# A change to a kernel

A Trainium2 kernel in Tile. Each change is traced through the code before it is run; then its result is given, and at the end why.

## The inputs

From the reference program:

~~~python
D_MODEL = 2048
BATCH = 1
SEQ = 256
DEPTH = 1
MEM_LEN = 256
DA_HEADS = 4
DA_HEAD_DIM = 128
DA_V_DIM = 2 * DA_HEAD_DIM
RET_HEADS = 4
RET_QK_DIM = 128
RET_V_DIM = 256
MIX_WIDTH = DA_HEADS * DA_V_DIM + RET_HEADS * RET_V_DIM
COL_SIZES = (
    DA_HEADS * 2 * DA_HEAD_DIM,
    DA_HEADS * 2 * DA_HEAD_DIM,
    DA_HEADS * DA_V_DIM,
    RET_HEADS * RET_QK_DIM,
    RET_HEADS * RET_QK_DIM,
    RET_HEADS * RET_V_DIM,
    RET_HEADS * RET_V_DIM,
)
IN_COLS = sum(COL_SIZES)
XATTN_HEADS = 4
XATTN_HEAD_DIM = D_MODEL // XATTN_HEADS
D_FF = ((8 * D_MODEL + 3 * 256 - 1) // (3 * 256)) * 256
BLOCK = 128
CHUNK = 128
NORM_EPS = 1e-6
NEG_INF = -1e30
D_MIX = D_MODEL
GM_WIDTH = D_MIX // 2
LRU_WIDTH = D_MIX - GM_WIDTH
GM_HEADS = 8
GM_HEAD_DIM = GM_WIDTH // GM_HEADS
LRU_HEADS = 8
LRU_BLOCK = LRU_WIDTH // LRU_HEADS
LRU_CONV = 4
LRU_C = 8.0
FFN_MULT = 3
D_FF_2 = FFN_MULT * D_MODEL
FFN_CONV = 3
IN_COLS_2 = 2 * GM_WIDTH + 2 * LRU_WIDTH
RMS_EPS = 1e-6
def setup_inputs(seed=0):
    out = dict(first_inputs(seed))
    for name, value in second_inputs(seed + 1).items():
        if name != "x":
            out[name + "_2"] = value
    return out
def setup_inputs(seed=0):
    import zlib
    import numpy as np
    out = dict(_drawn_inputs(seed))
    spreads = {}
    factors = {'lambda_q1': 5.186,
     'da_subln_g': 4.008,
     'norm_x_g': 8.0,
     'norm_mem_g': 8.0,
     'norm_ffn_g': 3.709,
     'gm_v_g_2': 3.795,
     'gm_v_b_2': 21.742,
     'lru_ba_2': 26.86,
     'lru_bx_2': 8.0,
     'ffn_conv_b_2': 4.709}
    for name, (base, spread) in spreads.items():
        noise = np.random.default_rng([zlib.crc32(name.encode()), seed]).standard_normal(out[name].shape)
        drawn = base * np.exp(spread * noise) if base else spread * noise
        out[name] = __import__('jax').numpy.asarray(drawn.astype(out[name].dtype))
    for name, factor in factors.items():
        out[name] = (out[name] * factor).astype(out[name].dtype)
    return out
~~~

## The kernel

This version passes the check below. Parts that the changes do not touch are left out, as marked.

~~~python
import math
from contextlib import ExitStack
import concourse.bass as bass
import concourse.tile as tile
from concourse import mybir
from concourse._compat import with_exitstack
F32 = mybir.dt.float32
F32R = mybir.dt.float32r
I32 = mybir.dt.int32
AF = mybir.ActivationFunctionType
ALU = mybir.AluOpType
AX = mybir.AxisListType
PSUM = bass.MemoryType.PSUM
P = 128
S = 256
D = 2048
KT = D // P
EPS = 1e-6
LN_EPS = 1e-5
LOOKAHEAD = 4
TAIL = 5
_COLS = [
    ("norm_mix_g", 16), ("norm_x_g", 16), ("norm_mem_g", 16), ("norm_ffn_g", 16),
    ("norm_f_g", 16), ("norm1_g_2", 16), ("norm2_g_2", 16), ("final_g_2", 16),
    ("da_subln_g", 2), ("lru_conv_w_2", 32), ("lru_conv_b_2", 8), ("lru_ba_2", 8),
    ("lru_bx_2", 8), ("lru_lambda_2", 8), ("gm_out_g_2", 8), ("lru_out_g_2", 8),
    ("ffn_conv_w_2", 288), ("ffn_conv_b_2", 96),
# ... lines 28 to 30 left out
_OFF = {}
_n = 0
for _name, _w in _COLS:
    _OFF[_name] = _n
    _n += _w
NPAR = _n
@with_exitstack
def tile_kernel(ctx, tc, x, xT, mem, memT, par, alibi, rdecay, ident_d, bc_rows, gm_wsT,
                lru_wa, lru_wx, w_in_f, w_in_t, w_o, w_xq, w_xk, w_xv, w_xo, w_gate, w_up, w_down,
                w_in2_f, w_in2_t, w_out2, w_up2, w_down2, out):
    nc = tc.nc
    V, A, T, G = nc.vector, nc.scalar, nc.tensor, nc.gpsimd
    cpool = ctx.enter_context(tc.tile_pool(name="cpool", bufs=1))
    wraw = ctx.enter_context(tc.tile_pool(name="wraw", bufs=3))
    whi = ctx.enter_context(tc.tile_pool(name="whi", bufs=5))
    wlo = ctx.enter_context(tc.tile_pool(name="wlo", bufs=5))
    tpool = ctx.enter_context(tc.tile_pool(name="tpool", bufs=58))
    spool = ctx.enter_context(tc.tile_pool(name="spool", bufs=8))
    psg = ctx.enter_context(tc.tile_pool(name="psg", bufs=2, space=PSUM))
    pss = ctx.enter_context(tc.tile_pool(name="pss", bufs=4, space=PSUM))
    cnt = [0]
    def nm(s):
        cnt[0] += 1
        return f"{s}_{cnt[0]}"
    def ft():
        return tpool.tile([P, 2, S], F32, tag="t", name=nm("f"))
    def rt():
        return tpool.tile([P, 2, S], F32R, tag="t", name=nm("r"))
    def flat(f):
        return f.rearrange("p a b -> p (a b)")
    class Pair:
        def __init__(self, joined):
            self.t = [rt(), rt()]
            self.joined = joined
        def hi(self, k):
            return self.t[k][:, 0, :] if self.joined else self.t[0][:, k, :]
        def lo(self, k):
            return self.t[k][:, 1, :] if self.joined else self.t[1][:, k, :]
        def both(self, k):
            return flat(self.t[k])
        def fill(self, src, gcols=None):
            if gcols is None and not self.joined:
                split(self.t[0], self.t[1], src)
            else:
                for k in range(2):
                    split(self.hi(k), self.lo(k), src[:, k, :], None if gcols is None else gcols[k])
            return self
    def st(n=2):
        return spool.tile([P, 8], F32, tag="s", name=nm("s"), bufs=32)[:, :n]
    def sps():
        return pss.tile([P, 512], F32, tag="p", name=nm("pp"))
    pr = cpool.tile([P, NPAR], F32, name="pr")
    xt = cpool.tile([P, 2, D], F32, name="xt")
    ident = cpool.tile([P, P], F32, name="ident")
    ones = cpool.tile([P, P], F32, name="ones")
    nc.sync.dma_start(out=pr[:, 0:16], in_=par[:, 0:16])
    mhalf = cpool.tile([P, 2], F32, name="mhalf")
# ... lines 88 to 90 left out
    def col(name, i=0):
        o = _OFF[name] + i
        return pr[:, o:o + 1]
    def cols(name, i, n):
        o = _OFF[name] + i
        return pr[:, o:o + n]
    def split(hi, lo, src, gcol=None):
        if gcol is None:
            A.copy(hi, src)
            V.tensor_tensor(lo, src, hi.bitcast(F32), ALU.subtract)
        else:
            A.activation(hi, src, AF.Identity, scale=gcol)
            V.scalar_tensor_tensor(lo, src, gcol, hi.bitcast(F32), ALU.mult, ALU.subtract)
    def xpose_split(src, c, gcols=None, joined=False):
        pt = sps().rearrange("p (k s) -> p k s", k=2)
        for k in range(2):
            for t in range(2):
                T.transpose(pt[:, k, t * P:(t + 1) * P], src[t][:, c + k * P:c + (k + 1) * P], ident)
        return Pair(joined).fill(pt, gcols)
    def mm3(out, lh, rh, start, stop):
        T.matmul(out, lhsT=lh[0], rhs=rh[0], start=start, stop=False)
        T.matmul(out, lhsT=lh[0], rhs=rh[1], start=False, stop=False)
        T.matmul(out, lhsT=lh[1], rhs=rh[0], start=False, stop=stop)
    def rsqrt(v, n):
        y = st(n)
        G.tensor_tensor(y, v, mhalf[:, :n], ALU.pow)
        return y
    class Sq:
        def __init__(self, pieces):
            self.n = pieces
            self.acc = spool.tile([P, 2, 8], F32, tag="sq", name=nm("sq"), bufs=8)[:, :, :pieces]
        def add(self, t, i, ap):
            junk = spool.tile([P, 512], F32, tag="junk", name=nm("junk"), bufs=1)[:, :ap.shape[-1]]
            A.activation(junk, ap, AF.Square, accum_out=self.acc[:, t, i:i + 1])
        def mean(self, n):
            v = st()
            V.tensor_reduce(v, self.acc, AX.X, ALU.add)
            return v
        def rstd(self, n, eps=EPS):
            v = self.mean(n)
            V.tensor_scalar(v, v, 1.0 / n, eps, ALU.mult, ALU.add)
            return rsqrt(v, 2)
    def rows(c):
        d = flat(ft())[:, 0:S]
        for t in range(2):
            V.tensor_scalar(d[:, t * P:(t + 1) * P], ident, c[:, t:t + 1], None, ALU.mult)
        ps = sps()
        T.matmul(ps[:, 0:S], lhsT=ones, rhs=d, start=True, stop=True)
        r = spool.tile([P, S], F32, tag="rows", name=nm("rows"), bufs=3)
        A.copy(r, ps[:, 0:S])
        return r
    def bc2(r):
        return r.unsqueeze(1).to_broadcast([P, 2, S])
    seq = [(w_in_f, 0, u) for u in range(2)]
    for i in range(2):
        seq += [(w_in_f, g, u) for g in (2 * i, 2 * i + 1, 4 + 2 * i, 5 + 2 * i) for u in range(2)
                if g > 0]
        seq += [(w_in_t, i, u) for u in range(4)]
    seq += [(w_in_f, g, u) for g in range(8, 12) for u in range(2)]
    seq += [(w_in_t, g, u) for g in range(2, 6) for u in range(4)]
    seq += [(w_o, g, u) for g in range(4) for u in range(4)]
    seq += [(w_xk, g, u) for g in range(8) for u in range(2)]
    seq += [(w_xv, g, u) for g in range(4) for u in range(4)]
    seq += [(w_xq, g, u) for g in range(8) for u in range(2)]
    seq += [(w_xo, g, u) for g in range(4) for u in range(4)]
    for g0, g1 in [(0, 6), (6, 11)]:
        seq += [(w, g, u) for g in range(g0, g1) for w in (w_gate, w_up) for u in range(4)]
        seq += [(w_down, g, u) for g in range(4) for u in range(g0, g1)]
    seq += [(w_in2_t, 2 + g, u) for g in range(2) for u in range(4)]
    seq += [(w_in2_f, 4 + g, u) for g in range(4) for u in range(2)]
    seq += [(w_in2_f, g, u) for g in range(4) for u in range(2)]
    seq += [(w_in2_t, g, u) for g in range(2) for u in range(4)]
    seq += [(w_out2, g, u) for g in range(4) for u in range(4)]
    for i in range(2):
        seq += [(w_up2, g + o, u) for g in range(12 * i, 12 * i + 12) for o in (0, 24) for u in range(2)]
        seq += [(w_down2, g, u) for g in range(4) for u in range(6 * i, 6 * i + 6)]
    feed = []
    pos = [0, 0]
    raws, last = [], [None]
    def fetch():
        w, g, u = seq[pos[0]]
        raw = wraw.tile([P, 2048], F32, tag="w", name=nm("w"))
        n = 2 if pos[0] == 0 else 1
        for i in range(n):
            c = slice(2048 // n * i, 2048 // n * (i + 1))
            last[0] = nc.sync.dma_start(out=raw[:, c], in_=w[g, u][:, c])
        raws.append(raw)
        pos[0] += 1
    def push():
        w, g, u = seq[pos[1] // 2]
        h = pos[1] % 2
        if not raws:
            fetch()
        r = raws[0][:, 1024 * h:1024 * h + 1024]
        if h == 1:
            raws.pop(0)
        pos[1] += 1
        if pos[1] > 2 * len(seq) - TAIL:
            hi, lo = [flat(rt()) for _ in range(2)], [flat(rt()) for _ in range(2)]
            for k in range(2):
                split(hi[k], lo[k], r[:, 512 * k:512 * k + 512])
        else:
            hi = whi.tile([P, 1024], F32R, tag="h", name=nm("wh"))
            lo = wlo.tile([P, 1024], F32R, tag="l", name=nm("wl"))
            split(hi, lo, r)
        feed.append((w, g, u, h, hi, lo))
    def half(w, g, u, h, n):
        while pos[1] < 2 * len(seq) and len(feed) < 1 + LOOKAHEAD:
            push()
        w_, g_, u_, h_, hi, lo = feed.pop(0)
        assert w_ is w and (g_, u_, h_) == (g, u, h)
        if isinstance(hi, list):
            return hi, lo
        hi, lo = [t.rearrange("p (k n) -> p k n", n=n) for t in (hi, lo)]
        return [hi[:, k, :] for k in range(1024 // n)], [lo[:, k, :] for k in range(1024 // n)]
    bg = []
    def tick():
        for g in list(bg):
            try:
                next(g)
            except StopIteration:
                bg.remove(g)
    def spawn(gen, delay=0):
        def late():
            for _ in range(delay):
                yield
            yield from gen
        bg.append(late())
    def need(lst, i):
        while lst[i] is None:
            assert bg
            tick()
        return lst[i]
    def gemm_fm(wap, g, acts):
        ps = psg.tile([P, 2, 512], F32, tag="g", name=nm("pg"))
        nu = len(acts) // 4
        for u in range(nu):
            for h in range(2):
                hi, lo = half(wap, g, u, h, 256)
                ops = [need(acts, 4 * u + 2 * h + k // 2) for k in range(4)]
                begin, end = u == 0 and h == 0, u == nu - 1 and h == 1
                def full(m, k, stop):
                    T.matmul(ps[:, m, :], lhsT=hi[k][:, m * P:(m + 1) * P], rhs=ops[k].both(k % 2),
                             start=begin and k == 0, stop=stop, skip_group_check=True)
                def low(m, k):
                    T.matmul(ps[:, m, S:], lhsT=lo[k][:, m * P:(m + 1) * P], rhs=ops[k].hi(k % 2),
                             start=False, stop=False, skip_group_check=True)
                for m in range(2):
                    wide_first = begin or (m == 0 and not end)
                    if wide_first:
                        for k in range(4):
                            full(m, k, False)
                    for k in range(4):
                        low(m, k)
                    if not wide_first:
                        for k in range(4):
                            full(m, k, end and k == 3)
                tick()
        return ps
    def gemm_tm(wap, g, acts, k0=0, ps=None, tail=0):
        if ps is None:
            ps = psg.tile([P, 2, 512], F32, tag="g", name=nm("pg"))
            ps = [ps[:, 0, :], ps[:, 1, :]]
        nu = len(acts) // 2
        later = []
        for u in range(nu):
            for h in range(2):
                hi, lo = half(wap, g, k0 + u, h, 512)
                a = need(acts, 2 * u + h)
                def part(t, u=u, h=h, hi=hi, lo=lo, a=a):
                    tsl = slice(t * P, (t + 1) * P)
                    for k in range(2):
                        mm3(ps[t], (a.hi(k)[:, tsl], a.lo(k)[:, tsl]), (hi[k], lo[k]),
                            u == 0 and h == 0 and k == 0, u == nu - 1 and h == 1 and k == 1)
                part(0)
                if 2 * u + h < 2 * nu - tail:
                    part(1)
                else:
                    later.append(part)
                tick()
        if tail:
            return lambda: [f(1) for f in later]
        return ps
    def evac_fm(ps, r):
        f = ft()
        A.copy(f, ps[:, :, S:])
        V.tensor_tensor(f, ps[:, :, 0:S], f, ALU.add)
        V.tensor_tensor(f, f, bc2(need(r, 0)), ALU.mult)
        return f
    def evac_tm(ps, c, func=AF.Identity):
        res = []
        for t in range(2):
            f = flat(ft())
            A.activation(f, ps[t], func, scale=need(c, 0)[:, t:t + 1])
            res.append(f)
        return res
    def evac_split(ps, c):
        res = []
        for t in range(2):
            hi, lo = flat(rt()), flat(rt())
            split(hi, lo, ps[t], need(c, 0)[:, t:t + 1])
            res.append((hi, lo))
        return res
    def xs(t, g):
        return xt[:, t, 512 * g:512 * g + 512]
    xrow = [xt[:, 0, :], xt[:, 1, :]]
    def add_x(ps, g):
        for t in range(2):
            V.tensor_tensor(xs(t, g), xs(t, g), ps[t], ALU.add)
    def operands(g, acts, gcols):
        for p in range(2):
            c = 4 * g + 2 * p
            acts[2 * g + p] = xpose_split(xrow, P * c, [gcols[:, c + j:c + j + 1] for j in range(2)], True)
            yield
    def next_in(g, acts, sq, gcols, after=None):
        if acts is not None:
            for _ in operands(g, acts, gcols):
                pass
        for t in range(2):
            sq.add(t, g, xs(t, g))
        if after is not None:
            after(g)
        yield
    def stats(sq, rc, rr=None):
        rc[0] = sq.rstd(D)
        if rr is not None:
            yield
            rr[0] = rows(rc[0])
        yield
    def load(src, p):
        f = ft()
        nc.sync.dma_start(out=f, in_=src[:, 2 * p:2 * p + 2, :])
        return f
    def load_split(f, gname, p, sq):
        a = Pair(True).fill(f, [col(gname, 2 * p + j) for j in range(2)])
        s = ft()
        A.activation(s, f, AF.Square)
        if sq:
            G.tensor_tensor(sq[0], sq[0], s, ALU.add)
        else:
            sq.append(s)
        return a
    def col_stats(sq, n):
        tot = sps()
        for t in range(2):
            for j in range(2):
                T.matmul(tot[:, t:t + 1], lhsT=sq[:, j, t * P:(t + 1) * P],
                         rhs=ones[:, 0:1], start=(j == 0), stop=(j == 1))
        v = st()
        V.tensor_scalar(v, tot[:, 0:2], 1.0 / n, EPS, ALU.mult, ALU.add)
        return rsqrt(v, 2)
    fs, h_a, sq1 = [], [None] * 8, []
    def x_gen():
        n = 0
        for step in "LWLLSWLLS,SWLLS,SLS,SS":
            if step == "L":
                fs.append(load(xT, len(fs)))
            elif step == "W":
                fetch()
            elif step == "S":
                h_a[n] = load_split(fs[n], "norm_mix_g", n, sq1)
                n += 1
            else:
                yield
    spawn(x_gen())
    tick()
    nc.sync.dma_start(out=ident, in_=ident_d)
    nc.sync.dma_start(out=pr[:, 16:], in_=par[:, 16:])
    def big(src):
        a = [ft(), ft()]
        for i in range(2):
            nc.sync.dma_start(out=a[i], in_=src[:, 2 * i:2 * i + 2, :])
        return a
    ps_q = gemm_fm(w_in_f, 0, h_a)
    al = big(alibi)
    rs1c = [col_stats(sq1[0], D)]
    rs1 = [rows(rs1c[0])]
    lam_init = 0.8 - 0.6 * math.exp(-0.3 * 0)
    neglam = cpool.tile([P, 1], F32, name="neglam")
    gda = cpool.tile([P, 2], F32, name="gda")
    def lambda_gen():
        lp = st()
        V.tensor_tensor(lp, cols("lambda_q1", 0, 2), cols("lambda_k1", 0, 2), ALU.mult)
        V.tensor_scalar(gda, cols("da_subln_g", 0, 2), 1.0 - lam_init, None, ALU.mult)
        yield
        lps = sps()
        T.matmul(lps[:, 0:2], lhsT=ones, rhs=lp, start=True, stop=True)
        le = st()
        A.activation(le, lps[:, 0:2], AF.Exp)
# ... lines 380 to 389 left out
        sq = Sq(1)
# ... lines 391 to 399 left out
    def parts(pair, sl):
        return [w[:, sl] for w in pair]
    def split_new(src):
        hi, lo = (flat(rt())[:, :src.shape[-1]] for _ in range(2))
        split(hi, lo, src)
        return hi, lo
# ... lines 406 to 459 left out
    def ret_scores(h, q, k):
        ps = sps()
        mm3(ps[:, 0:S], parts(k, slice(0, P)), q, True, True)
        mm3(ps[:, S:S + P], parts(k, slice(P, S)), parts(q, slice(P, S)), True, True)
        f = flat(ft())[:, 0:3 * P]
        V.tensor_tensor(f[:, 0:S], ps[:, 0:S], rd[h // 2][:, h % 2, :], ALU.mult)
        V.tensor_tensor(f[:, S:S + P], ps[:, S:S + P], rd[h // 2][:, h % 2, 0:P], ALU.mult)
        pT = split_new(f)
        rp[h] = pT
        yield
    def ret_av(h, v):
        ro[h] = av_stage(rp[h], v, (h % 2) * 256)
        yield
    def ret_gate(h, sr):
        for t in range(2):
            V.tensor_tensor(ro[h][:, t, :], ro[h][:, t, :], sr[t][:, 256 * (h % 2):256 * (h % 2) + 256],
                            ALU.mult)
        yield
        mixed[4 + h] = xpose_split([ro[h][:, 0, :], ro[h][:, 1, :]], 0)
        yield
# ... lines 480 to 500 left out
    def mem_gen():
# ... lines 502 to 504 left out
        for p in range(KT // 2):
            hm_a[p] = load_split(fm[p], "norm_mem_g", p, sqm)
            if p + 2 < KT // 2:
                fm.append(load(memT, p + 2))
            yield
        yield
# ... lines 511 to 514 left out
        yield
    spawn(mem_gen(), 2)
    sqx = Sq(4)
    hx_a = [None] * 8
    rsxc, rsx = [None], [None]
    for g in range(4):
        add_x(gemm_tm(w_o, g, mixed), g)
        spawn(next_in(g, None, sqx, None), 1)
    def chain(gens):
        for g in gens:
            yield from g
    xk = []
    for g in range(8):
        ps = gemm_fm(w_xk, g, hm_a)
        if g == 1:
            spawn(stats(sqx, rsxc, rsx))
        xk.append(Pair(False).fill(evac_fm(ps, rsm)))
    xv = []
    for g in range(4):
        if g == 3:
            spawn(chain([operands(i, hx_a, cols("norm_x_g", 0, 16)) for i in range(4)]))
        xv.append(evac_split(gemm_tm(w_xv, g, hm_a), rsmc))
    xo = [None] * 8
    def x_head(g, q, k, v):
        ps = sps().rearrange("p (t k) -> p t k", t=2)
        for t in range(2):
            for m in range(4):
                a, b = q[m // 2], k[m // 2]
                mm3(ps[:, t, :], parts((a.hi(m % 2), a.lo(m % 2)), slice(t * P, (t + 1) * P)),
                    (b.hi(m % 2), b.lo(m % 2)), m == 0, m == 3)
        mx = st()
        V.tensor_reduce(mx, ps, AX.X, ALU.max)
        V.tensor_scalar(mx, mx, -(512 ** -0.5), None, ALU.mult)
        sm = st()
        e = ft()
        for t in range(2):
            A.activation(e[:, t, :], ps[:, t, :], AF.Exp, bias=mx[:, t:t + 1], scale=512 ** -0.5,
                         accum_out=sm[:, t:t + 1])
        yield
# ... lines 554 to 557 left out
        yield
        pt = sps().rearrange("p (k q) -> p k q", k=2)
        for kt in range(2):
            for t in range(2):
                T.transpose(pt[:, kt, t * P:(t + 1) * P], e[:, t, kt * P:(kt + 1) * P], ident)
        pT = Pair(False).fill(pt)
        yield
        for mp in range(2):
            po = sps().rearrange("p (m q) -> p m q", m=2)
            for m in range(2):
                c = (2 * mp + m) * P
                for kt in range(2):
                    mm3(po[:, m, :], parts(v[kt], slice(c, c + P)), (pT.hi(kt), pT.lo(kt)),
                        kt == 0, kt == 1)
            xo[2 * g + mp] = Pair(False).fill(po)
            yield
    for g in range(4):
        xq = [Pair(False).fill(evac_fm(gemm_fm(w_xq, 2 * g + j, hx_a), rsx)) for j in range(2)]
        spawn(x_head(g, xq, xk[2 * g:2 * g + 2], xv[g]), 1)
    sqf = Sq(4)
    hf_a = [None] * 8
    rsf = [None]
    for g in range(4):
        add_x(gemm_tm(w_xo, g, xo), g)
        spawn(next_in(g, hf_a, sqf, cols("norm_ffn_g", 0, 16)), 1)
    gg = cpool.tile([P, 16], F32, name="gg")
    V.tensor_tensor(gg, cols("norm_f_g", 0, 16), cols("norm1_g_2", 0, 16), ALU.mult)
    sq_f, sq_1 = Sq(4), Sq(4)
    h2_a = [None] * 8
    def ffn_pairs(s, acts, i):
        for p in range(2):
            acts[i + p] = xpose_split(s, 256 * p)
        yield
    def second_norm(g):
        gf = flat(ft())
        nc.sync.dma_start(out=gf, in_=bc_rows[g].partition_broadcast(P))
        for t in range(2):
            V.tensor_tensor(xs(t, g), xs(t, g), gf, ALU.mult)
            sq_1.add(t, g, xs(t, g))
    for g0, g1 in [(0, 6), (6, 11)]:
        acts = [None] * (2 * (g1 - g0))
        for g in range(g0, g1):
            ps = gemm_tm(w_gate, g, hf_a)
            if g == 0:
                rsf[0] = sqf.rstd(D)
            s = evac_tm(ps, rsf, AF.Silu)
            ps = gemm_tm(w_up, g, hf_a)
            for t in range(2):
                V.scalar_tensor_tensor(s[t], ps[t], rsf[0][:, t:t + 1], s[t], ALU.mult, ALU.mult)
            spawn(ffn_pairs(s, acts, 2 * (g - g0)))
        for g in range(4):
            add_x(gemm_tm(w_down, g, acts, g0), g)
            if g0 > 0:
                spawn(next_in(g, h2_a, sq_f, gg, second_norm), 1)
    def tok(ins):
        tc.stamp_issue_order_token(ins.ins, "tables")
        return ins
    rfc, r1c, r1r = [None], [None], [None]
    def x_norms():
# ... lines 617 to 630 left out
    c8 = cpool.tile([P, 2, 8], F32, name="c8")
    def softplus():
        lam = cols("lru_lambda_2", 0, 8)
        nl, ea, s_, q_, pz = st(8), st(8), st(8), st(8), st(8)
        V.tensor_scalar(nl, lam, -1.0, None, ALU.mult)
# ... lines 636 to 654 left out
    def v_norm(t):
# ... lines 656 to 658 left out
        for g in range(2):
            V.tensor_scalar(vg[t][g], vg[t][g], nmu, None, ALU.add)
            junk = spool.tile([P, 512], F32, tag="junk", name=nm("junk"), bufs=1)
# ... lines 662 to 672 left out
        for g in range(2):
            ps = sps()
            for h in range(4):
                hs = slice(h * P, (h + 1) * P)
                T.matmul(ps[:, hs], lhsT=ws[g][:, hs], rhs=vg[t][g][:, hs], start=True, stop=True)
            for h in range(4):
                hs = slice(h * P, (h + 1) * P)
                V.tensor_scalar(vg[t][g][:, hs], ps[:, hs], col("gm_bs_2", 4 * g + h), None, ALU.add)
            yield
    ws = [flat(f) for f in big(gm_wsT)]
    for f in ws:
        f3 = f.rearrange("p (h t) -> p h t", t=P)
# ... lines 685 to 688 left out
        ps = gemm_tm(w_in2_t, 2 + g, h2_a)
# ... lines 690 to 718 left out
        r_, i_ = ft(), ft()
# ... lines 720 to 804 left out
        ps = gemm_tm(w_in2_t, g, h2_a)
# ... lines 806 to 818 left out
    def conv3(z, c0):
        y = ft()
        for j in range(2):
            c = c0 + j
            A.activation(y[:, j, :], z[:, j, :], AF.Identity, scale=col("ffn_conv_w_2", 192 + c),
                         bias=col("ffn_conv_b_2", c))
            for d in range(1, 3):
                V.scalar_tensor_tensor(y[:, j, d:], z[:, j, :S - d], col("ffn_conv_w_2", 96 * (2 - d) + c),
                                       y[:, j, d:], ALU.mult, ALU.add)
        return y
    sq_o = Sq(4)
    for hf in range(2):
        acts = []
        for g in range(12 * hf, 12 * hf + 12):
            ps = gemm_fm(w_up2, g, h3_a)
            if g == 0:
                spawn(stats(sq3, r3c, r3))
            gate = conv3(evac_fm(ps, r3), 2 * g)
            A.activation(gate, gate, AF.Gelu_apprx_tanh)
            val = conv3(evac_fm(gemm_fm(w_up2, 24 + g, h3_a), r3), 48 + 2 * g)
            V.tensor_tensor(gate, gate, val, ALU.mult)
            acts.append(Pair(False).fill(gate))
        if hf == 0:
            for g in range(4):
                add_x(gemm_tm(w_down2, g, acts), g)
    gf = []
    for g in range(4):
        f = flat(ft())
        nc.sync.dma_start(out=f, in_=bc_rows[4 + g].partition_broadcast(P))
        gf.append(f)
    for g in range(3):
        add_x(gemm_tm(w_down2, g, acts, 6), g)
        for t in range(2):
            sq_o.add(t, g, xs(t, g))
            V.tensor_tensor(xs(t, g), xs(t, g), gf[g], ALU.mult)
    ps = [sps(), sps()]
    second = gemm_tm(w_down2, 3, acts, 6, ps, TAIL)
    for t in range(2):
        if t == 1:
# ... lines 858 to 864 left out
        for g in range(4):
            if g == 3:
                V.scalar_tensor_tensor(xs(t, g), xs(t, g), rc, gf[g], ALU.mult, ALU.mult)
            elif g == 1:
                V.tensor_scalar(xs(t, g), xs(t, g), rc, None, ALU.mult)
            else:
                A.activation(xs(t, g), xs(t, g), AF.Identity, scale=rc)
            nc.sync.dma_start(out=out[t][:, 512 * g:512 * g + 512], in_=xs(t, g))
def _shape_constants():
    import numpy as np
    p = np.arange(P, dtype=np.float64)[:, None]
    al = np.zeros((P, 4, S), np.float32)
    rd = np.zeros((P, 4, S), np.float32)
    j = np.arange(S, dtype=np.float64)[None, :]
    for h in range(4):
        slope = 2.0 ** (-8.0 * (h + 1) / 4)
        dist = P + p - j
        al[:, h, :] = np.where(dist >= 0, -slope * dist, -1e30)
        lg = float(np.float32(np.log(1.0 - 2.0 ** (-5.0 - h))))
        rd[:, h, :] = np.where(j >= p, np.exp(lg * np.maximum(j - p, 0)) * 128 ** -0.5, 0.0)
    return al, rd, np.eye(P, dtype=np.float32)
def kernel(**inputs):
    import numpy as np
    import concourse.bacc as _bacc
    from concourse.bass_utils import run_bass_kernel_spmd as _run
    inp = {k: np.asarray(v) for k, v in inputs.items()}
    def fmaj(a):
        return np.ascontiguousarray(a.T.reshape(-1, P, a.shape[0]).transpose(1, 0, 2))
    def wtile(w, n):
        K, N = w.shape
        kts = 2048 // n
        b = w.reshape(K // (P * kts), kts, P, N // n, n).transpose(3, 0, 2, 1, 4)
        return np.ascontiguousarray(b).reshape(N // n, K // (P * kts), P, 2048)
    par = np.concatenate(
        [inp[n].reshape(-1, P).T.reshape(P, w) for n, w in _COLS], axis=1)
    al, rd, eye = _shape_constants()
    w1 = inp["w_in"][0]
    w2 = inp["w_in_2"][0]
    arrays = {
        "x": inp["x"].reshape(2, P, D),
        "xT": fmaj(inp["x"][0]),
        "mem": inp["mem"].reshape(2, P, D),
        "memT": fmaj(inp["mem"][0]),
        "par": np.ascontiguousarray(par),
        "alibi": al,
        "rdecay": rd,
        "ident": eye,
        "bc_rows": np.concatenate([inp[n].reshape(-1, 512) for n in
                                   ("norm_f_g", "final_g_2", "gm_v_g_2", "gm_v_b_2")], axis=0),
        "gm_wsT": np.ascontiguousarray(inp["gm_ws_2"][0].transpose(2, 0, 1)).reshape(P, 4, S),
        "lru_wa": np.ascontiguousarray(inp["lru_wa_2"][0].transpose(1, 0, 2)).reshape(P, 4, S),
        "lru_wx": np.ascontiguousarray(inp["lru_wx_2"][0].transpose(1, 0, 2)).reshape(P, 4, S),
        "w_in_f": wtile(np.concatenate([w1[:, 0:2048], w1[:, 3072:4096]], axis=1), 256),
        "w_in_t": wtile(np.concatenate([w1[:, 2048:3072], w1[:, 4096:6144]], axis=1), 512),
        "w_o": wtile(inp["w_o"][0], 512),
        "w_xq": wtile(inp["w_xq"][0], 256),
        "w_xk": wtile(inp["w_xk"][0], 256),
        "w_xv": wtile(inp["w_xv"][0], 512),
        "w_xo": wtile(inp["w_xo"][0], 512),
        "w_gate": wtile(inp["w_gate"][0], 512),
        "w_up": wtile(inp["w_up"][0], 512),
        "w_down": wtile(inp["w_down"][0], 512),
        "w_in2_f": wtile(w2[:, 2048:4096], 256),
        "w_in2_t": wtile(w2[:, 0:2048], 512),
        "w_out2": wtile(np.concatenate([inp["w_out_2"][0][1024:], inp["w_out_2"][0][:1024]], axis=0), 512),
        "w_up2": wtile(inp["ffn_w_up_2"][0], 256),
        "w_down2": wtile(inp["ffn_w_down_2"][0], 512),
    }
    nc = _bacc.Bacc("TRN2", target_bir_lowering=False, num_devices=1)
    feed, args = {}, []
    for n, a in arrays.items():
        feed[f"in_{n}_dram"] = a
        args.append(nc.dram_tensor(f"in_{n}_dram", a.shape, mybir.dt.from_np(a.dtype), kind="ExternalInput").ap())
    args.append(nc.dram_tensor("out_0_dram", (2, P, D), F32, kind="ExternalOutput").ap())
    with tile.TileContext(nc, schedule_with_timeline_sim=True) as tc:
        tile_kernel(tc, *args)
    r = _run(nc, [feed], core_ids=[0])
    return np.asarray(r.results[0]["out_0_dram"]).reshape(1, S, D)
~~~

## The check

Each version is built for the chip and then run in the instruction-level simulator with its race detector on. The run must end, and the outputs must be finite and agree with the reference within bounds. A version can fail by a data race, a semaphore race, a deadlock, NaN or inf, wrong values, a read of memory that it has not written, or a refusal by the build. The simulator fills memory that was never written with NaN and refuses most reads of bytes that still belong to an earlier tile. Tile gives a tile its slot at its first write; tiles of one tag take their slots in the order in which the code first writes them, while other ready work may be reordered; a deadlock over slots is found when the kernel is built.

## Change 1, to the kernel above

~~~diff
--- before.py
+++ after.py
@@ -18,6 +18,8 @@
 EPS = 1e-6
 LN_EPS = 1e-5
 LOOKAHEAD = 4
+PARTS = [(0, 4), (4, 8), (8, 11)]
+KINDS = "NSNSNSNN"
 TAIL = 5
 _COLS = [
     ("norm_mix_g", 16), ("norm_x_g", 16), ("norm_mem_g", 16), ("norm_ffn_g", 16),
@@ -36,17 +38,18 @@
 NPAR = _n
 @with_exitstack
 def tile_kernel(ctx, tc, x, xT, mem, memT, par, alibi, rdecay, ident_d, bc_rows, gm_wsT,
-                lru_wa, lru_wx, w_in_f, w_in_t, w_o, w_xq, w_xk, w_xv, w_xo, w_gate, w_up, w_down,
+                lru_wa, lru_wx, w_in_f, w_in_t, w_o, w_xq, w_xk, w_xv, w_xo, w_gu, w_down,
                 w_in2_f, w_in2_t, w_out2, w_up2, w_down2, out):
     nc = tc.nc
     V, A, T, G = nc.vector, nc.scalar, nc.tensor, nc.gpsimd
     cpool = ctx.enter_context(tc.tile_pool(name="cpool", bufs=1))
     wraw = ctx.enter_context(tc.tile_pool(name="wraw", bufs=3))
+    wsum = ctx.enter_context(tc.tile_pool(name="wsum", bufs=2))
     whi = ctx.enter_context(tc.tile_pool(name="whi", bufs=5))
     wlo = ctx.enter_context(tc.tile_pool(name="wlo", bufs=5))
-    tpool = ctx.enter_context(tc.tile_pool(name="tpool", bufs=58))
+    tpool = ctx.enter_context(tc.tile_pool(name="tpool", bufs=54))
     spool = ctx.enter_context(tc.tile_pool(name="spool", bufs=8))
-    psg = ctx.enter_context(tc.tile_pool(name="psg", bufs=2, space=PSUM))
+    psg = ctx.enter_context(tc.tile_pool(name="psg", bufs=4, space=PSUM))
     pss = ctx.enter_context(tc.tile_pool(name="pss", bufs=4, space=PSUM))
     cnt = [0]
     def nm(s):
@@ -75,8 +78,42 @@
                 for k in range(2):
                     split(self.hi(k), self.lo(k), src[:, k, :], None if gcols is None else gcols[k])
             return self
+    class Quad:
+        def __init__(self, kind, src, gcols=None):
+            f = ft()
+            for k in range(2):
+                if gcols is not None:
+                    A.activation(f[:, k, :], src[:, k, :], AF.Identity, scale=gcols[k])
+            if gcols is None:
+                A.copy(f, src)
+            self.raw = [rt(), rt()]
+            split(self.raw[0], self.raw[1], f)
+            A1, A2 = f[:, :, 0:P], f[:, :, P:]
+            e = ft()
+            if kind == "N":
+                x = rt()
+                V.tensor_tensor(e[:, :, 0:P], A1, A2, ALU.subtract)
+                split(x[:, :, 0:P], x[:, :, P:], e[:, :, 0:P])
+                self.x = [x[:, :, 0:P], x[:, :, P:]]
+            else:
+                b = e.rearrange("p a (b n) -> p (a b) n", b=2)
+                V.tensor_tensor(b[:, 0, :], A2[:, 0, :], A2[:, 1, :], ALU.add)
+                V.tensor_tensor(b[:, 2, :], A2[:, 0, :], A1[:, 0, :], ALU.subtract)
+                V.tensor_tensor(b[:, 1, :], A1[:, 0, :], b[:, 0, :], ALU.subtract)
+                V.tensor_tensor(b[:, 3, :], A1[:, 1, :], b[:, 1, :], ALU.add)
+                x = [rt(), rt()]
+                split(x[0], x[1], e)
+                self.x = [t.rearrange("p a (b n) -> p (a b) n", b=2) for t in x]
+        def blk(self, k, t):
+            return [r[:, k, t * P:(t + 1) * P] for r in self.raw]
+        def diff(self, k):
+            return [r[:, k, :] for r in self.x]
+        def sums(self, i):
+            return [r[:, i, :] for r in self.x]
     def st(n=2):
         return spool.tile([P, 8], F32, tag="s", name=nm("s"), bufs=32)[:, :n]
+    def gps():
+        return psg.tile([P, 512], F32, tag="g", name=nm("pg"))
     def sps():
         return pss.tile([P, 512], F32, tag="p", name=nm("pp"))
     pr = cpool.tile([P, NPAR], F32, name="pr")
@@ -101,11 +138,13 @@
         else:
             A.activation(hi, src, AF.Identity, scale=gcol)
             V.scalar_tensor_tensor(lo, src, gcol, hi.bitcast(F32), ALU.mult, ALU.subtract)
-    def xpose_split(src, c, gcols=None, joined=False):
+    def xpose_split(src, c, gcols=None, joined=False, quad=None):
         pt = sps().rearrange("p (k s) -> p k s", k=2)
         for k in range(2):
             for t in range(2):
                 T.transpose(pt[:, k, t * P:(t + 1) * P], src[t][:, c + k * P:c + (k + 1) * P], ident)
+        if quad is not None:
+            return Quad(quad, pt, gcols)
         return Pair(joined).fill(pt, gcols)
     def mm3(out, lh, rh, start, stop):
         T.matmul(out, lhsT=lh[0], rhs=rh[0], start=start, stop=False)
@@ -153,8 +192,8 @@
     seq += [(w_xv, g, u) for g in range(4) for u in range(4)]
     seq += [(w_xq, g, u) for g in range(8) for u in range(2)]
     seq += [(w_xo, g, u) for g in range(4) for u in range(4)]
-    for g0, g1 in [(0, 6), (6, 11)]:
-        seq += [(w, g, u) for g in range(g0, g1) for w in (w_gate, w_up) for u in range(4)]
+    for g0, g1 in PARTS:
+        seq += [(w_gu, g, u) for g in range(g0, g1) for u in range(8)]
         seq += [(w_down, g, u) for g in range(4) for u in range(g0, g1)]
     seq += [(w_in2_t, 2 + g, u) for g in range(2) for u in range(4)]
     seq += [(w_in2_f, 4 + g, u) for g in range(4) for u in range(2)]
@@ -166,7 +205,10 @@
         seq += [(w_down2, g, u) for g in range(4) for u in range(6 * i, 6 * i + 6)]
     feed = []
     pos = [0, 0]
-    raws, last = [], [None]
+    def kind(w, u):
+        return KINDS[u] if w is w_gu else "N"
+    pieces = [(w, g, u, i) for w, g, u in seq for i in ((0, 1) if kind(w, u) == "N" else "acbd")]
+    raws, last, sums = [], [None], {}
     def fetch():
         w, g, u = seq[pos[0]]
         raw = wraw.tile([P, 2048], F32, tag="w", name=nm("w"))
@@ -177,32 +219,46 @@
         raws.append(raw)
         pos[0] += 1
     def push():
-        w, g, u = seq[pos[1] // 2]
-        h = pos[1] % 2
+        w, g, u, i = pieces[pos[1]]
         if not raws:
             fetch()
-        r = raws[0][:, 1024 * h:1024 * h + 1024]
-        if h == 1:
+        raw = raws[0]
+        if i in (1, "d"):
             raws.pop(0)
         pos[1] += 1
-        if pos[1] > 2 * len(seq) - TAIL:
+        if pos[1] > len(pieces) - TAIL:
             hi, lo = [flat(rt()) for _ in range(2)], [flat(rt()) for _ in range(2)]
             for k in range(2):
-                split(hi[k], lo[k], r[:, 512 * k:512 * k + 512])
+                split(hi[k], lo[k], raw[:, 1024 * i + 512 * k:1024 * i + 512 * k + 512])
         else:
-            hi = whi.tile([P, 1024], F32R, tag="h", name=nm("wh"))
-            lo = wlo.tile([P, 1024], F32R, tag="l", name=nm("wl"))
-            split(hi, lo, r)
-        feed.append((w, g, u, h, hi, lo))
-    def half(w, g, u, h, n):
-        while pos[1] < 2 * len(seq) and len(feed) < 1 + LOOKAHEAD:
+            if i == "c":
+                hi, lo = flat(rt()), flat(rt())
+            else:
+                hi = whi.tile([P, 1024], F32R, tag="h", name=nm("wh"))
+                lo = wlo.tile([P, 1024], F32R, tag="l", name=nm("wl"))
+            b = raw.rearrange("p (b n) -> p b n", n=512)
+            if i == "a":
+                sums["b"] = wsum.tile([P, 2, 512], F32, tag="t", name=nm("wt"))
+                V.tensor_tensor(sums["b"], b[:, 3:4, :].to_broadcast([P, 2, 512]), b[:, 0:3:2, :], ALU.subtract)
+            if i == "c":
+                d = sums["d"] = wsum.tile([P, 2, 512], F32, tag="t", name=nm("wt"))
+                V.tensor_tensor(d[:, 0, :], sums["b"][:, 0, :], b[:, 2, :], ALU.subtract)
+                V.tensor_tensor(d[:, 1, :], d[:, 0, :], b[:, 1, :], ALU.add)
+            if i in ("b", "d"):
+                src = sums.pop(i).rearrange("p b n -> p (b n)")
+            else:
+                src = raw[:, {0: slice(0, 1024), 1: slice(1024, 2048), "a": slice(0, 1024),
+                              "c": slice(1024, 1536)}[i]]
+            split(hi, lo, src)
+        feed.append((w, g, u, i, hi, lo))
+    def half(w, g, u, i, n):
+        while pos[1] < len(pieces) and len(feed) < 1 + LOOKAHEAD:
             push()
-        w_, g_, u_, h_, hi, lo = feed.pop(0)
-        assert w_ is w and (g_, u_, h_) == (g, u, h)
+        w_, g_, u_, i_, hi, lo = feed.pop(0)
+        assert w_ is w and (g_, u_, i_) == (g, u, i)
         if isinstance(hi, list):
             return hi, lo
-        hi, lo = [t.rearrange("p (k n) -> p k n", n=n) for t in (hi, lo)]
-        return [hi[:, k, :] for k in range(1024 // n)], [lo[:, k, :] for k in range(1024 // n)]
+        return [[t[:, k * n:(k + 1) * n] for k in range(t.shape[-1] // n)] for t in (hi, lo)]
     bg = []
     def tick():
         for g in list(bg):
@@ -222,7 +278,7 @@
             tick()
         return lst[i]
     def gemm_fm(wap, g, acts):
-        ps = psg.tile([P, 2, 512], F32, tag="g", name=nm("pg"))
+        ps = [gps(), gps()]
         nu = len(acts) // 4
         for u in range(nu):
             for h in range(2):
@@ -230,10 +286,10 @@
                 ops = [need(acts, 4 * u + 2 * h + k // 2) for k in range(4)]
                 begin, end = u == 0 and h == 0, u == nu - 1 and h == 1
                 def full(m, k, stop):
-                    T.matmul(ps[:, m, :], lhsT=hi[k][:, m * P:(m + 1) * P], rhs=ops[k].both(k % 2),
+                    T.matmul(ps[m], lhsT=hi[k][:, m * P:(m + 1) * P], rhs=ops[k].both(k % 2),
                              start=begin and k == 0, stop=stop, skip_group_check=True)
                 def low(m, k):
-                    T.matmul(ps[:, m, S:], lhsT=lo[k][:, m * P:(m + 1) * P], rhs=ops[k].hi(k % 2),
+                    T.matmul(ps[m][:, S:], lhsT=lo[k][:, m * P:(m + 1) * P], rhs=ops[k].hi(k % 2),
                              start=False, stop=False, skip_group_check=True)
                 for m in range(2):
                     wide_first = begin or (m == 0 and not end)
@@ -249,8 +305,7 @@
         return ps
     def gemm_tm(wap, g, acts, k0=0, ps=None, tail=0):
         if ps is None:
-            ps = psg.tile([P, 2, 512], F32, tag="g", name=nm("pg"))
-            ps = [ps[:, 0, :], ps[:, 1, :]]
+            ps = [gps(), gps()]
         nu = len(acts) // 2
         later = []
         for u in range(nu):
@@ -271,10 +326,46 @@
         if tail:
             return lambda: [f(1) for f in later]
         return ps
+    def gemm_q(wap, g, acts, sums_done):
+        M = [None] * 8
+        n = len(acts)
+        ks = [kind(wap, u) for u in range(n)]
+        total = {m: sum(1 if k == "S" else 2 if m in (2, 3, 4, 5) else 0 for k in ks) for m in range(1, 8)}
+        done = [0] * 8
+        def prod(m, a, b):
+            if M[m] is None:
+                M[m] = gps() if m in (2, 3, 4, 5) else sps()
+            done[m] += 1
+            mm3(M[m], a, b, done[m] == 1, done[m] == total[m])
+        for u in range(n):
+            a = need(acts, u)
+            if ks[u] == "N":
+                plan = [(0, [(2, 0, 0, 0), (2, 0, 1, 1), (4, 1, 0, 0), (4, 1, 1, 1)]),
+                        (1, [(5, 1, 1, 0), (5, 1, 0, 1), (3, "D", 1, 0), (3, "D", 0, 1)])]
+                for i, ops in plan:
+                    hi, lo = half(wap, g, u, i, 512)
+                    for m, t, k, b in ops:
+                        prod(m, a.diff(k) if t == "D" else a.blk(k, t), (hi[b], lo[b]))
+                    tick()
+            else:
+                plan = [("a", [(1, a.blk(0, 0), 0), (2, a.blk(1, 0), 1)]),
+                        ("c", [(3, a.sums(3), 0)]),
+                        ("b", [(5, a.sums(0), 0), (7, a.sums(2), 1)]),
+                        ("d", [(6, a.sums(1), 0), (4, a.blk(1, 1), 1)])]
+                for i, ops in plan:
+                    hi, lo = half(wap, g, u, i, 512)
+                    for m, x, b in ops:
+                        prod(m, x, (hi[b], lo[b]))
+                    if i in "cd":
+                        tick()
+            if "S" not in ks[u + 1:]:
+                sums_done(M)
+        return M
     def evac_fm(ps, r):
         f = ft()
-        A.copy(f, ps[:, :, S:])
-        V.tensor_tensor(f, ps[:, :, 0:S], f, ALU.add)
+        for m in range(2):
+            A.copy(f[:, m, :], ps[m][:, S:])
+            V.tensor_tensor(f[:, m, :], ps[m][:, 0:S], f[:, m, :], ALU.add)
         V.tensor_tensor(f, f, bc2(need(r, 0)), ALU.mult)
         return f
     def evac_tm(ps, c, func=AF.Identity):
@@ -297,14 +388,15 @@
     def add_x(ps, g):
         for t in range(2):
             V.tensor_tensor(xs(t, g), xs(t, g), ps[t], ALU.add)
-    def operands(g, acts, gcols):
+    def operands(g, acts, gcols, kinds=None):
         for p in range(2):
             c = 4 * g + 2 * p
-            acts[2 * g + p] = xpose_split(xrow, P * c, [gcols[:, c + j:c + j + 1] for j in range(2)], True)
-            yield
-    def next_in(g, acts, sq, gcols, after=None):
+            acts[2 * g + p] = xpose_split(xrow, P * c, [gcols[:, c + j:c + j + 1] for j in range(2)], True,
+                                          None if kinds is None else kinds[2 * g + p])
+            yield
+    def next_in(g, acts, sq, gcols, after=None, kinds=None):
         if acts is not None:
-            for _ in operands(g, acts, gcols):
+            for _ in operands(g, acts, gcols, kinds):
                 pass
         for t in range(2):
             sq.add(t, g, xs(t, g))
@@ -579,7 +671,7 @@
     rsf = [None]
     for g in range(4):
         add_x(gemm_tm(w_xo, g, xo), g)
-        spawn(next_in(g, hf_a, sqf, cols("norm_ffn_g", 0, 16)), 1)
+        spawn(next_in(g, hf_a, sqf, cols("norm_ffn_g", 0, 16), None, KINDS), 1)
     gg = cpool.tile([P, 16], F32, name="gg")
     V.tensor_tensor(gg, cols("norm_f_g", 0, 16), cols("norm1_g_2", 0, 16), ALU.mult)
     sq_f, sq_1 = Sq(4), Sq(4)
@@ -587,27 +679,39 @@
     def ffn_pairs(s, acts, i):
         for p in range(2):
             acts[i + p] = xpose_split(s, 256 * p)
-        yield
+            yield
     def second_norm(g):
         gf = flat(ft())
         nc.sync.dma_start(out=gf, in_=bc_rows[g].partition_broadcast(P))
         for t in range(2):
             V.tensor_tensor(xs(t, g), xs(t, g), gf, ALU.mult)
             sq_1.add(t, g, xs(t, g))
-    for g0, g1 in [(0, 6), (6, 11)]:
+    for g0, g1 in PARTS:
         acts = [None] * (2 * (g1 - g0))
         for g in range(g0, g1):
-            ps = gemm_tm(w_gate, g, hf_a)
+            m, u2, u3 = flat(ft()), flat(ft()), flat(ft())
+            def early(M):
+                A.copy(m, M[1])
+                V.tensor_tensor(u2, M[6], m, ALU.add)
+                V.tensor_tensor(u3, M[7], u2, ALU.add)
+            M = gemm_q(w_gu, g, hf_a, early)
             if g == 0:
                 rsf[0] = sqf.rstd(D)
-            s = evac_tm(ps, rsf, AF.Silu)
-            ps = gemm_tm(w_up, g, hf_a)
-            for t in range(2):
-                V.scalar_tensor_tensor(s[t], ps[t], rsf[0][:, t:t + 1], s[t], ALU.mult, ALU.mult)
+            r = [rsf[0][:, t:t + 1] for t in range(2)]
+            s = [flat(ft()), flat(ft())]
+            V.tensor_tensor(s[0], M[2], m, ALU.add)
+            A.activation(s[0], s[0], AF.Silu, scale=r[0])
+            V.tensor_tensor(s[1], M[4], u3, ALU.add)
+            A.activation(s[1], s[1], AF.Silu, scale=r[1])
+            V.tensor_tensor(u2, M[5], u2, ALU.add)
+            V.tensor_tensor(u3, M[5], u3, ALU.add)
+            V.tensor_tensor(u2, M[3], u2, ALU.add)
+            V.scalar_tensor_tensor(s[0], u2, r[0], s[0], ALU.mult, ALU.mult)
+            V.scalar_tensor_tensor(s[1], u3, r[1], s[1], ALU.mult, ALU.mult)
             spawn(ffn_pairs(s, acts, 2 * (g - g0)))
         for g in range(4):
             add_x(gemm_tm(w_down, g, acts, g0), g)
-            if g0 > 0:
+            if g1 == PARTS[-1][1]:
                 spawn(next_in(g, h2_a, sq_f, gg, second_norm), 1)
     def tok(ins):
         tc.stamp_issue_order_token(ins.ins, "tables")
@@ -895,6 +999,12 @@
         kts = 2048 // n
         b = w.reshape(K // (P * kts), kts, P, N // n, n).transpose(3, 0, 2, 1, 4)
         return np.ascontiguousarray(b).reshape(N // n, K // (P * kts), P, 2048)
+    def wquad(a, b):
+        def blocks(w):
+            return w.reshape(-1, 2, P, w.shape[1] // 512, 512).transpose(3, 0, 2, 1, 4)
+        a, b = blocks(a), blocks(b)
+        q = np.concatenate([a, b[:, :, :, ::-1]], axis=3)
+        return np.ascontiguousarray(q).reshape(q.shape[0], q.shape[1], P, 2048)
     par = np.concatenate(
         [inp[n].reshape(-1, P).T.reshape(P, w) for n, w in _COLS], axis=1)
     al, rd, eye = _shape_constants()
@@ -921,8 +1031,7 @@
         "w_xk": wtile(inp["w_xk"][0], 256),
         "w_xv": wtile(inp["w_xv"][0], 512),
         "w_xo": wtile(inp["w_xo"][0], 512),
-        "w_gate": wtile(inp["w_gate"][0], 512),
-        "w_up": wtile(inp["w_up"][0], 512),
+        "w_gu": wquad(inp["w_gate"][0], inp["w_up"][0]),
         "w_down": wtile(inp["w_down"][0], 512),
         "w_in2_f": wtile(w2[:, 2048:4096], 256),
         "w_in2_t": wtile(w2[:, 0:2048], 512),
~~~

### Trace

**1. Hunks in order.**
- `PARTS` and `KINDS` constants are added.
- `w_gate`/`w_up` become one argument, `w_gu`.
- Pools: new `wsum` (2 slots), `tpool` 58 to 54, `psg` 2 to 4.
- `Quad` is added, with tiles from tag "t". `gps()` is a one-bank PSUM tile.
- `xpose_split` gains `quad`.
- `seq` runs over `PARTS`. `pieces` replaces the two halves, and `push`/`half` handle "a","c","b","d".
- `gemm_fm`, `gemm_tm` and `evac_fm` use two one-bank tiles.
- `gemm_q` is new. `operands`/`next_in` carry `kinds`.
- `ffn_pairs` yields per pair. The FFN loop is rebuilt on the products M1 to M7.
- On the host, `wquad` packs the weights.

**2. Space.** `tpool` drops four slots of 2 KiB, so -8 KiB per partition. `wsum` adds two of [2,512] fp32, 4 KiB each, so +8 KiB. The net is zero. In PSUM, `psg` had two slots of two banks and now has four of one, with four in `pss`: eight banks, as the Trainium skill's PSUM page allows.

**3. Weight packing.** `blocks` turns [2048,5632] into (11,8,128,2,512). Concatenating `a` with `b[:, :, :, ::-1]` gives block 0 = gate k0 (B11), 1 = gate k1 (B21), 2 = up k1 (B22), 3 = up k0 (B12). Unit u covers rows 256u onward, and `hf_a[2*g+p]` covers columns `P*c` with c = 4g+2p, hence the same rows. The dictionary order `w_xo, w_gu, w_down` matches the signature.

**4. Do the S products form the right sums?** With A11 = blk(0,0), A12 = blk(1,0), A21 = blk(0,1), A22 = blk(1,1):
- `b[:,0]` = A21+A22 = S1; `b[:,1]` = A11-S1 = -S2; `b[:,2]` = A21-A11 = -S3; `b[:,3]` = A12-S2 = S4.
- Weights: `sums["b"]` = (B12-B11, B12-B22) = (T1, -T3). `d[:,0]` = T1-B22 = -T2. `d[:,1]` = B21-T2 = -T4.
- Products: M1 = A11·B11, M2 = A12·B21, M3 = S4·B22, M5 = S1·T1, M7 = S3·T3 and M6 = S2·T2 (signs cancel), M4 = -A22·T4.

The evacuation takes M1+M2, then U3+M4 (the minus already inside), U3+M5 and U2+M5+M3. Those are Winograd's four results.

**5. And the N units?** Piece 0: M2 gets A11·B11 + A12·B21, M4 gets A21·B11 + A22·B21. Piece 1 holds blocks 2 and 3, so M5 gets A22·B22 + A21·B12. M3 gets `diff(1)`·B22 + `diff(0)`·B12, with diff = token block 0 minus block 1. M3+M5 therefore gives token block 0's up projection. Correct.

**6. Accumulation flags.** `KINDS` has five N and three S. `total` for 2 to 5 is 5·2+3 = 13, and for 1, 6, 7 it is 3. Executed: M2 10+3, M3 10+3, M4 10+3, M5 10+3, the others 3. Start falls on the first matmul only, since `mm3` passes `start` once. Each M owns a bank, so no other group's start clears its bits.

**7. `if "S" not in ks[u + 1:]` is true at u = 5, 6 and 7.** Does calling `early` three times spoil anything? M1, M6 and M7 are finished at u = 5 and are not written later in that trip. `m`, `u2`, `u3` are rewritten with identical values before `V.tensor_tensor(u2, M[5], u2, ALU.add)`. Only work is repeated; values stand.

**8. Piece order.** `"acbd"` in `pieces` equals the plan order a, c, b, d. At "a" `sums["b"]` is written; "c" reads it and writes `sums["d"]`; "b" and "d" pop them. The raw is popped from `raws` at "d", after its last read at "c". The two `wsum` slots hold b and d; the next unit's b waits for the split at "b", earlier in code. At "c", `src` is 512 wide and `flat(rt())` is 512 wide; `half` slices it into one block, and `ops` uses only index 0. The tail pieces are `w_down2`, so i is 0 or 1 and the arithmetic works.

**9. Weight slots.** At most five entries sit in `feed`; the next push follows, in code, the matmuls of the popped one. `whi`/`wlo` with five slots suffice, and "c" avoids them.

**10. PSUM slots.** M2, M4, M5, M3 fill `psg` in that order, and the evacuation of each precedes the next `gemm_q` in code. `pss`: M1, M7, M6 take three. Could a transpose then wait behind them? `ffn_pairs` takes its first step at the first tick and the second at the second tick, both within u = 0, before M1's first write. The last `next_in`, delayed by one, also runs on the second tick of u = 0. No `sps` tile is asked for while all are stuck.

**11. Does `bufs=54` still hold the live tiles?** Cross attention: after `w_xv`, `hx_a` 16 + `xk` 16 + `xv` 16 = 48. During the second `xq` of head 0: first pair 2, `f` 1, second pair 2, total 53. The head's score stage then frees `xq` and two `xk` pairs before `e` is written. While `hx_a` fills, each tick's pair follows the last read of an `hm_a` pair, holding that sum at 16+16+12 = 44.
FFN 1: `hf_a` is 5·3 + 3·4 = 27, acts at most 16. In a part's last trip: 27+12, plus `m`,`u2`,`u3`, two `s`, and up to about four "c" tiles, near 48. While `w_xo` runs: `xo` 16 + 21 + temporaries, about 41.
End: 24 acts + 4 `gf` + 20 tail tiles = 48.
All fit, with one slot spare at the tightest.

**12. Left-out code.** `mix_gen`, `lru_in` and others draw on "t" and may take `gemm_fm` results; their lines are left out and cannot be counted.

**13. Operands and unwritten bytes.** Each vector add reads at most one PSUM tensor (`M[6]` with `m`, `M[5]` with `u2`), as the PSUM page requires. All operands start at partition 0. For kind "N" only `e[:, :, 0:P]` is written and only that is read; `x` is filled in both halves. For "S" all four blocks of `e` are written before `split(x[0], x[1], e)`. GpSimd gets no PSUM operand.

**14. Parts and tail of FFN 1.** `gemm_tm(w_down, g, acts, g0)` has nu = 4, 4, 3, units g0 to g1-1, matching `seq`. `g1 == PARTS[-1][1]` spawns `next_in` only after the last part's `add_x`. `rsf[0]` is set after `gemm_q` of g = 0, when all `sqf` pieces are queued. `evac_fm` adds `ps[m][:, 0:S]` and `ps[m][:, S:]`, as before.

**15. Precision.** The sums are formed in fp32 and then split into hi and lo, and all three products of the split are kept. Winograd's cancellation costs a small factor over fp32 rounding.

**16. Weighing.** Algebra, flags, piece order and slots close. The riskiest new access is the read of M1, M6, M7 in `early` before `gemm_q` ends, closed by `total` being 3 for those and S occurring last at u = 5. Remaining doubt is slot pressure under 54 in unseen stages. The forecast is a pass.

Verdict before the run: it passes the check (chance of passing: 84 in 100).

### Result

The version passed the check. It also gave the right result on a Trainium2 chip.

## Why change 1 passed

A near version deadlocked:

~~~text
DeadlockException: Deadlock detected!
Tile r_926_4896 (needed by I-4990, InstTensorTensor from kernel.py::137) is waiting for a slot of tag 't' of pool 'tpool' (bufs=50); all of that tag's slots are held by f_939_4983, r_684_3529, r_685_3530, r_699_3625, r_700_3626, r_719_3733, r_720_3734, r_734_3829, r_735_3830, r_749_3925, r_750_3926, r_764_4021, r_765_4022, r_779_4117, r_780_4118, r_794_4213, r_795_4214, r_819_4361, r_820_4362, r_821_4365, r_822_4366, r_845_4507, r_846_4508, r_847_4511, r_848_4512, r_871_4653, r_872_4654, r_873_4657, r_874_4658, r_881_4686, r_882_4687, r_886_4713, r_887_4714, r_892_4742, r_893_4743, r_897_4769, [cut]
[cut]
~~~

From that version to this one:

~~~diff
--- before.py
+++ after.py
@@ -46,7 +46,7 @@
     wraw = ctx.enter_context(tc.tile_pool(name="wraw", bufs=3))
     wsum = ctx.enter_context(tc.tile_pool(name="wsum", bufs=2))
-    whi = ctx.enter_context(tc.tile_pool(name="whi", bufs=6))
-    wlo = ctx.enter_context(tc.tile_pool(name="wlo", bufs=6))
-    tpool = ctx.enter_context(tc.tile_pool(name="tpool", bufs=50))
+    whi = ctx.enter_context(tc.tile_pool(name="whi", bufs=5))
+    wlo = ctx.enter_context(tc.tile_pool(name="wlo", bufs=5))
+    tpool = ctx.enter_context(tc.tile_pool(name="tpool", bufs=54))
     spool = ctx.enter_context(tc.tile_pool(name="spool", bufs=8))
     psg = ctx.enter_context(tc.tile_pool(name="psg", bufs=4, space=PSUM))
@@ -232,6 +232,9 @@
                 split(hi[k], lo[k], raw[:, 1024 * i + 512 * k:1024 * i + 512 * k + 512])
         else:
-            hi = whi.tile([P, 1024], F32R, tag="h", name=nm("wh"))
-            lo = wlo.tile([P, 1024], F32R, tag="l", name=nm("wl"))
+            if i == "c":
+                hi, lo = flat(rt()), flat(rt())
+            else:
+                hi = whi.tile([P, 1024], F32R, tag="h", name=nm("wh"))
+                lo = wlo.tile([P, 1024], F32R, tag="l", name=nm("wl"))
             b = raw.rearrange("p (b n) -> p b n", n=512)
             if i == "a":
@@ -242,5 +245,4 @@
                 V.tensor_tensor(d[:, 0, :], sums["b"][:, 0, :], b[:, 2, :], ALU.subtract)
                 V.tensor_tensor(d[:, 1, :], d[:, 0, :], b[:, 1, :], ALU.add)
-                hi, lo = hi[:, 0:512], lo[:, 0:512]
             if i in ("b", "d"):
                 src = sums.pop(i).rearrange("p b n -> p (b n)")
@@ -357,6 +359,6 @@
                     if i in "cd":
                         tick()
-                if "S" not in ks[u + 1:]:
-                    sums_done(M)
+            if "S" not in ks[u + 1:]:
+                sums_done(M)
         return M
     def evac_fm(ps, r):
@@ -710,5 +712,5 @@
         for g in range(4):
             add_x(gemm_tm(w_down, g, acts, g0), g)
-            if g0 > 0:
+            if g1 == PARTS[-1][1]:
                 spawn(next_in(g, h2_a, sq_f, gg, second_norm), 1)
     def tok(ins):
~~~

The tightest place in the printed code is the first cross-attention head. `xq = [Pair(False).fill(evac_fm(gemm_fm(w_xq, 2 * g + j, hx_a), rsx)) for j in range(2)]` runs while `xk` (8 pairs), `xv` (4 × 4 tiles) and `hx_a` (8 pairs) are all still to be read: 48 slots of tag 't'. The first query pair and its evacuated `f` make 51; the second pair with its own `f` makes 53. `bufs=54` leaves one spare.

The near version, with `bufs=50`, stops at 51. Its message fits: r_684 to r_795 are eight pairs (`xk`), r_819 to r_874 are twelve `xv` tiles, and r_881 onward is likely `hx_a`. f_939 is the evacuated tile. `Pair(False)` is evaluated before its argument, so r_926 bears an earlier number. I-4990 is the `lo` subtraction in `split`, likely the first query pair's. It must read f_939, so f_939 cannot leave before r_926 has a slot. The list is cut, so its remaining holders are inferred.

The deciding rule, slots given at first write with a build-time deadlock, comes from the stated Tile rules and the message. The arithmetic of the products M1 to M7 closes separately: `total` is 13 for M2 to M5 and 3 for M1, M6 and M7, each in its own bank.

The trace in hindsight. Step 11 decided it: its 48, then 53 of 54, recounts exactly, and names the very place where the near version stopped at 51. The other sums also recount: 27 tiles for `hf_a`, 21 while `w_xo` runs, 48 at the end, and a net of zero KiB for the pools. Step 16 put the riskiest access at the reads in `early`; that closes, but the near run shows the narrower margin was step 11's. The result settles step 12's doubt about tag 't' in the left-out stages for this build, and bears out step 15's estimate of precision within the check's bounds. The correct chip run is a separate result.

To carry over. When a change shrinks a shared tile pool, count live tiles at every stage, including ones whose main loop it leaves alone, and add the source and both split outputs that must be held together.
